# A change to a kernel

A Trainium2 kernel in raw Bass. Each change is traced through the code before it is run; then its result is given, and at the end why.

## The inputs

From the reference program:

~~~python
D_MODEL = 2048
BATCH = 1
SEQ = 256
DEPTH = 2
CHUNK = 64
QBLOCK = 128
N_A_LAYERS = DEPTH // 2
N_B_LAYERS = DEPTH - N_A_LAYERS
EXPAND = 2
W_A = EXPAND * D_MODEL
POOL_WINDOWS = (2, 4, 8, 16)
N_POOL_GROUPS = len(POOL_WINDOWS)
G_A = W_A // N_POOL_GROUPS
N_HEADS = 16
QK_NOPE = 128
QK_ROPE = 64
QK_HEAD = QK_NOPE + QK_ROPE
V_HEAD = 128
KV_LORA = 512
Q_LORA = 512
W_B = N_HEADS * V_HEAD
ROPE_THETA = 10000.0
EPS = 1e-6
DEPTH_2 = 1
HEAD_DIM = 64
A_HEADS = 16
A_KV_HEADS = 2
WINDOW = 128
BLOCK = 128
B_HEADS = 16
KV_RANK = 256
IDX_HEADS = 16
IDX_DIM = 64
TOPK_MAX = 256
NUM_BUCKETS = 32
MAX_DISTANCE = 128
D_FF = 5632
CONV_WIDTH = 3
NEG_INF = -1e30
IDX_SCALE = IDX_DIM ** -0.5 * IDX_HEADS ** -0.5
MIX_WIDTH = (A_HEADS + B_HEADS) * HEAD_DIM
A_Q = A_HEADS * HEAD_DIM
A_KV = A_KV_HEADS * HEAD_DIM
B_Q = B_HEADS * HEAD_DIM
I_Q = IDX_HEADS * IDX_DIM
IN_WIDTH = A_Q + 2 * A_KV + B_Q + KV_RANK + I_Q + IDX_DIM + IDX_HEADS
_drawn_inputs = setup_inputs
def setup_inputs(seed=0):
    out = dict(first_inputs(seed))
    for name, value in second_inputs(seed + 1).items():
        if name != "x":
            out[name + "_2"] = value
    return out
def setup_inputs(seed=0):
    import zlib
    import numpy as np
    out = dict(_drawn_inputs(seed))
    spreads = {}
    factors = {'a_norm_g': 3.294,
     'a_scale': 4.562,
     'kv_norm_g': 8.0,
     'kv_latent_g': 8.0,
     'k_norm_g': 8.0,
     'b_norm_g': 8.0,
     'b_q_latent_g': 8.0,
     'b_q_norm_g': 8.0,
     'norm_attn_2': 17.196,
     'attn_sinks_2': 64.0,
     'kv_norm_2': 64.0,
     'norm_ffn_2': 33.792,
     'conv_b_2': 62.104,
     'norm_final_2': 7.812,
     'b_mod_2': 3.54,
     'rel_bias_2': 8.0}
    for name, (base, spread) in spreads.items():
        noise = np.random.default_rng([zlib.crc32(name.encode()), seed]).standard_normal(out[name].shape)
        drawn = base * np.exp(spread * noise) if base else spread * noise
        out[name] = __import__('jax').numpy.asarray(drawn.astype(out[name].dtype))
    for name, factor in factors.items():
        out[name] = (out[name] * factor).astype(out[name].dtype)
    return out
~~~

## The kernel

This version passes the check below. Parts that the changes do not touch are left out, as marked.

~~~python
from contextlib import ExitStack, contextmanager
import numpy as np
import concourse.bass as bass
from concourse import mybir
F32 = mybir.dt.float32
F32R = mybir.dt.float32r
I32 = mybir.dt.int32
ALU = mybir.AluOpType
ACT = mybir.ActivationFunctionType
AX = mybir.AxisListType
P = 128
TOK = 256
HALVES = TOK // P
D = 2048
KD = D // P
# ... lines 16 to 23 left out
NOPE, ROPE, VD, LORA = 128, 64, 128, 512
# ... lines 25 to 42 left out
RING = 4
AHEAD = 3
SLAB_K = 2
SLAB_N = 512
SLAB = SLAB_K * SLAB_N
SC = P + TOK
V_A_NORM, V_A_SCALE, V_KV_NORM, V_KV_LAT, V_B_NORM, V_Q_LAT = 0, 16, 48, 64, 68, 84
# ... lines 50 to 52 left out
TWO_PI_A = 6.28125
TWO_PI_B = float(np.float32(np.round((2 * np.pi - TWO_PI_A) * 2 ** 21) / 2 ** 21))
TWO_PI_C = float(2 * np.pi - TWO_PI_A - TWO_PI_B)
ROUND = 1.5 * 2 ** 23
PI_CLAMP = 3.1415925
def constants():
# ... lines 59 to 72 left out
    parts["inv_freq"] = np.tile(np.float32(10000.0) ** (-np.arange(0, ROPE, 2, dtype=np.float32) / np.float32(ROPE)), 4)[:, None]
# ... lines 74 to 86 left out
    return np.ascontiguousarray(np.concatenate([a.astype(np.float32) for a in parts.values()], 1)), cols
class Count:
    def __init__(self):
        self.base, self.k, self.i, self.per = 0, 0, None, 0
    def enter(self, i, per):
        self.i, self.per, self.base, self.k = i, per, self.base + self.k, 0
    def leave(self, n):
        assert self.k == self.per, (self.k, self.per)
        self.base, self.k, self.i = self.base + n * self.per, 0, None
    def step(self, n=1):
        self.k += n
    def value(self, add=0):
        v = self.base + self.k + add
        return v if self.i is None else self.i * self.per + v
    def total(self):
        assert self.i is None
        return self.base + self.k
    def slot(self, ring):
        assert self.i is None or self.per % ring == 0
        return (self.base + self.k) % ring
    def turn(self, ring, add=0):
        v = (self.base + self.k) // ring + add
        return v if self.i is None else self.i * (self.per // ring) + v
# ... lines 110 to 117 left out
def two_block_kernel(nc, t, out, cols):
    fixed = ExitStack()
    with fixed:
        def sb(name, shape, dt=F32, scope=fixed):
            return scope.enter_context(nc.sbuf_tensor(name, shape, dt))
        def sem(name):
            return fixed.enter_context(nc.semaphore(name))
        xT = sb("xT", [P, KD, TOK])
        h_hi = sb("h_hi", [P, KD, TOK], F32R)
        h_lo = sb("h_lo", [P, KD, TOK], F32R)
# ... lines 128 to 130 left out
        tmp = [sb(f"tmp{s}", [P, 4, TOK]) for s in range(2)]
# ... lines 132 to 136 left out
        rms_inv = sb("rms_inv", [P, TOK])
# ... lines 138 to 144 left out
        cos = sb("cos", [P, TOK])
        sin = sb("sin", [P, TOK])
        def tab(name, a=0, b=None, rows=P):
            lo, hi = cols[name]
            return table[0:rows, lo + a:(hi if b is None else lo + b)]
        acc = [fixed.enter_context(nc.psum_tensor(f"acc{s}", [P, 4, TOK], F32)) for s in range(2)]
        sums = fixed.enter_context(nc.psum_tensor("sums", [P, 2, 512], F32))
        side = fixed.enter_context(nc.psum_tensor("side", [P, 2, 512], F32))
        rms_sum, lat_sum = sums[:, 0, 0:TOK], sums[:, 1, 0:TOK]
# ... lines 154 to 169 left out
        with ExitStack() as scope:
            hk_hi = sb("hk_hi", [P, KD, TOK], F32R, scope)
            hk_lo = sb("hk_lo", [P, KD, TOK], F32R, scope)
        with ExitStack() as scope:
            c_hi = sb("c_hi", [P, 4, TOK], F32R, scope)
            c_lo = sb("c_lo", [P, 4, TOK], F32R, scope)
            q_hi = sb("q_hi", [P, 4, TOK], F32R, scope)
            q_lo = sb("q_lo", [P, 4, TOK], F32R, scope)
            gate_b = sb("gate_b", [P, HEADS, TOK], F32, scope)
            kr_raw = sb("kr_raw", [P, TOK], F32, scope)
            kr_swap = sb("kr_swap", [P, TOK], F32, scope)
            kr_rot = sb("kr_rot", [P, TOK], F32, scope)
            kr_sq = sb("kr_sq", [ROPE, TOK], F32, scope)
            kq = [sb(f"kq{s}", [P, 4, TOK], F32, scope) for s in range(2)]
            qr = [sb(f"qr{s}", [P, TOK], F32, scope) for s in range(2)]
            vs = [sb(f"vs{s}", [P, HALVES, 2 * VD], F32, scope) for s in range(2)]
# ... lines 186 to 192 left out
            m_probT = sb("m_probT", [P, 2, SC], F32, scope)
            m_out = sb("m_out", [P, 2, TOK], F32, scope)
            m_max = sb("m_max", [P, 2, 2], F32, scope)
            m_neg = sb("m_neg", [P, 2, 2], F32, scope)
# ... lines 197 to 203 stand in the diff
            bias = sb("bias", [P, HEADS, TOK], F32, scope)
            kiwi = sb("kiwi", [KW, TOK], F32, scope)
            ki_dup = sb("ki_dup", [P, TOK], F32, scope)
            ka_dup = sb("ka_dup", [P, 2, TOK], F32, scope)
# ... lines 208 to 233 left out
        raw_landed = [sem(f"raw_landed{s}") for s in range(RING)]
        hi_ready = sem("hi_ready")
        lo_ready = sem("lo_ready")
        slab_used = sem("slab_used")
        acc_taken = [sem(f"acc_taken{s}") for s in range(2)]
        ident_in, table_in, vec_in, x_in, rel_in, pos_in, bias_in, bias_out, sinks_in = map(sem, (
            "ident_in", "table_in", "vec_in", "x_in", "rel_in", "pos_in", "bias_in", "bias_out", "sinks_in"))
# ... lines 241 to 248 stand in the diff
        mod_landed = [sem(f"mod_landed{s}") for s in range(2)]
        lat_sq, lat_stat, lat_std, lat_norm, lat_hi_ready, lat_lo_ready = map(sem, (
            "lat_sq", "lat_stat", "lat_std", "lat_norm", "lat_hi_ready", "lat_lo_ready"))
        angle_ready, trig_ready, kr_ready, kr_done = map(sem, ("angle_ready", "trig_ready", "kr_ready", "kr_done"))
        m_ksq, m_sq, m_swapped, m_folded, gate_ready, m_stat, m_std, m_recip, m_diag_ready, m_spread, m_kinv_ready, m_qk, m_score, m_max_ready, m_exp, m_prob_ready, \
            m_turned, m_turned_in, m_pv, m_out_ready, m_mix_hi, mix_lo = map(sem, (
                "m_ksq", "m_sq", "m_swapped", "m_folded", "gate_ready", "m_stat", "m_std", "m_recip", "m_diag_ready", "m_spread", "m_kinv_ready", "m_qk", "m_score", "m_max_ready",
                "m_exp", "m_prob_ready", "m_turned", "m_turned_in", "m_pv", "m_out_ready", "m_mix_hi", "mix_lo"))
        side_done, side_taken, bias_ready = map(sem, ("side_done", "side_taken", "bias_ready"))
        idx_dots, idx_relu, idx_added = map(sem, ("idx_dots", "idx_relu", "idx_added"))
        att = []
        for kind in ("win", "sel"):
            att.append({n: sem(f"{kind}_{n}") for n in (
                "score", "max", "exp", "inv", "prob", "turned", "turned_in", "pv", "mix_hi", "mix_lo")})
        conv_silu_ready, f_hi_ready, f_lo_ready = map(sem, ("conv_silu_ready", "f_hi_ready", "f_lo_ready"))
        fin_ready, fin_turned = sem("fin_ready"), sem("fin_turned")
        y_stored = [sem(f"y_stored{s}") for s in range(2)]
        y_copied = sem("y_copied")
        dve_step = sem("dve_step")
        mod_started = sem("mod_started")
        mod_step = sem("mod_step")
# ... lines 270 to 281 left out
        def _(sp):
# ... lines 283 to 289 left out
            def stream(w, rows, row0, col0, n=SLAB_N):
                for r in range(0, rows, SLAB_K * P):
                    load(w[bass.ds(row0 + r, SLAB_K * P), bass.ds(col0, n)], SLAB_K, n)
# ... lines 293 to 300 left out
            for row, swapped, g in ((V_KR, V_KRS, t["k_norm_g"]), (V_QR, V_QRS, t["b_q_norm_g"][0])):
                for rep in range(2):
                    sp.dma_start(rows[0][row:row + 1, rep * ROPE:(rep + 1) * ROPE], g[NOPE:QK].unsqueeze(0)).then_inc(vec_in, 16)
                    for half in range(2):
                        lo = rep * ROPE + half * (ROPE // 2)
                        frm = NOPE + (1 - half) * (ROPE // 2)
                        sp.dma_start(rows[0][swapped:swapped + 1, lo:lo + ROPE // 2],
                                     g[frm:frm + ROPE // 2].unsqueeze(0)).then_inc(vec_in, 16)
# ... lines 309 to 311 left out
            with loop(sp, GROUPS, [(slabs, 56)]) as g:
                for half in range(2):
                    stream(a_in, D, 0, g * G_A + half * SLAB_N)
                for half in range(2):
                    stream(a_in, D, 0, g * G_A + (W_A + half * SLAB_N))
                for half in range(2):
                    stream(a_group, G_A, g * G_A, half * SLAB_N)
                for m in range(4):
                    stream(a_out, G_A, g * G_A, m * SLAB_N)
            stream(t["kv_w_a"], D, 0, 0)
            load(t["kv_w_a"][:, LORA:LORA + ROPE], KD, ROPE)
            stream(t["b_w_in"][0], D, 0, 0)
            with loop(sp, 2, [(slabs, 16)]) as i:
                for m in range(2):
                    stream(t["b_w_in"][0], D, 0, i * 1024 + (m + 1) * SLAB_N)
            def pair(p):
                stream(t["kv_w_b"], LORA, 0, p * 512)
                stream(t["b_w_q_b"][0], LORA, 0, p * 384, 384)
            with loop(sp, PAIRS // 2, [(slabs, 8)]) as i:
                pair(i * 2)
                pair(i * 2 + 1)
            for w in (t["b_w_out"][0],):
                with loop(sp, 2, [(slabs, 16)]) as i:
                    for m in range(2):
                        stream(w, D, 0, i * 1024 + m * SLAB_N)
            w_in = t["w_in_2"][0]
            with loop(sp, 3, [(slabs, 16)]) as i:
                for m in range(2):
                    stream(w_in, D, 0, i * 1024 + m * SLAB_N)
            stream(w_in, D, 0, 6 * SLAB_N)
# ... lines 342 to 374 left out
        def _(gp):
            gp.wait_ge(csilu_ready, 1)
# ... lines 377 to 382 left out
            with loop(gp, 6, [(slabs, 2 * KD), (steps, 4 * KD - 2)]) as v:
                mod_load(v, 0)
                mod_load(v, 1)
                gp.wait_ge(mod_ready, v + 1)
                for j in range(2 * KD):
                    s, k = j % 2, j // 2
                    a = mod_acc[:, s * 1024:(s + 1) * 1024]
                    gp.wait_ge(mod_landed[s], slabs.turn(2, 1) * 16)
                    gp.sem_inc(mod_started, 1)
                    slabs.step()
                    if k == 0:
                        gp.tensor_scalar(a, mod_raw[s][:, :], silu_c[:, 0:1], 1.0, ALU.mult, ALU.mult).then_inc(mod_step, 1)
                        steps.step()
                    else:
                        gp.tensor_scalar(mod_raw[s][:, :], mod_raw[s][:, :], silu_c[:, k:k + 1], 1.0, ALU.mult, ALU.mult)\
                            .then_inc(mod_step, 1)
                        steps.step()
                        gp.wait_ge(mod_step, steps.value())
                        gp.tensor_tensor(a, a, mod_raw[s][:, :], ALU.add).then_inc(mod_step, 1)
                        steps.step()
# ... lines 403 to 408 stand in the diff
                                 tab(kind).unsqueeze(1).broadcast_to([P, HEADS, TOK]), ALU.add).then_inc(bias_ready, 1)
            def scale(kind):
                for p in range(TILES):
                    gp.wait_ge(att[kind]["inv"], p + 1)
                    pr, inv = prob[p % AHEAD], a_inv[p % AHEAD]
                    for half, (lo, hi) in enumerate(((0, P), (P, SC))):
                        for e in range(2):
                            last = gp.tensor_scalar(pr[:, e, lo:hi], pr[:, e, lo:hi], inv[:, half, e:e + 1], 1.0, ALU.mult, ALU.mult)
                    last.then_inc(att[kind]["prob"], 1)
            bias_mask("window_mask", 0)
# ... lines 419 to 424 stand in the diff
            def split(n):
                for _ in range(n):
                    s = slabs.slot(RING)
                    act.wait_ge(raw_landed[s], slabs.turn(RING, 1) * 16)
                    act.wait_ge(slab_used, slabs.value(1))
                    act.activation(w_hi[s][:, :], raw[s][:, :], ACT.Copy).then_inc(hi_ready, 1)
                    slabs.step()
            def split_queries(n):
                for _ in range(n):
                    s = slabs.slot(RING)
                    act.wait_ge(raw_landed[s], slabs.turn(RING, 1) * 16)
# ... lines 436 to 440 left out
            def product(n):
                done.step(n)
                act.wait_ge(slab_used, done.value(RING))
                s = macros.slot(2)
                return s
            def taken(ins):
                ins.then_inc(acc_taken[macros.slot(2)], 1)
                macros.step()
            vec_src = [
                (0, V_A_NORM, 16, t["a_norm_g"][0]), (0, V_A_SCALE, 32, t["a_scale"][0]), (0, V_KV_NORM, 16, t["kv_norm_g"]),
                (0, V_KV_LAT, 4, t["kv_latent_g"]), (0, V_B_NORM, 16, t["b_norm_g"][0]), (0, V_Q_LAT, 4, t["b_q_latent_g"][0]),
# ... lines 452 to 457 left out
            act.dma_start(pos[:, :], t["positions"][0:1, :].broadcast_to([P, TOK])).then_inc(pos_in, 16)
            def square(m, buffers=tmp):
                if m >= 2:
                    act.wait_ge(sq_summed, groups.value(-1))
                act.activation(buffers[m % 2][:, :, :], xT[:, 4 * m:4 * m + 4, :], ACT.Square).then_inc(sq_ready, 1)
                groups.step()
# ... lines 464 to 482 stand in the diff
                    norms.step()
                    act.wait_ge(norm_ready, norms.value())
                    x = tmp[j // 2 % 2][:, j % 2 * 2:j % 2 * 2 + 2, :]
                    if shift is None:
                        last = act.activation(hi[:, 2 * j:2 * j + 2, :], x, ACT.Copy)
                    else:
                        for n in range(2):
# ... lines 490 to 496 stand in the diff
            pools = Count()
            with loop(act, GROUPS, [(slabs, 56), (done, 56), (macros, 10), (pools, 2)]) as g:
                def pooled_hi(q):
                    pools.step()
                    act.wait_ge(pool_ready, pools.value())
                    act.activation(pool_hi[:, 4 * q:4 * q + 4, :], tmp[q][:, :, :], ACT.Copy).then_inc(pool_hi_ready, 1)
                def y_split(q):
                    act.wait_ge(acc_taken[macros.slot(2)], macros.turn(2, 2))
                    macros.step()
                    act.activation(y_hi[:, 4 * q:4 * q + 4, :], tmp[q][:, :, :], ACT.Copy).then_inc(y_hi_ready, 1)
                done.step(16)
# ... lines 508 to 513 left out
                for q in range(2):
                    s = product(8)
# ... lines 516 to 527 left out
            def latent(a, b):
                after_taken()
                act.activation(b[:, :, :], a[:, :, :], ACT.Square).then_inc(lat_sq, 1)
                lats.step()
            def latent_split(a, hi, k):
                act.wait_ge(lat_stat, lats.value())
                act.activation(rms_std[:, :], lat_sum, ACT.Sqrt, bias=eps[:, :], scale=1.0 / (k * P)).then_inc(lat_std, 1)
                act.wait_ge(lat_norm, lats.value())
                act.activation(hi[:, :, :], a[:, 0:k, :], ACT.Copy).then_inc(lat_hi_ready, 1)
            def swap_halves(o, x):
                for n in range(2):
                    to, x0 = n * ROPE, x[n]
# ... lines 540 to 542 left out
            h_split(hi=hk_hi)
            split(4)
            for m in range(2):
                square(m, kq)
            h_split()
# ... lines 548 to 554 stand in the diff
            after_taken()
# ... lines 556 to 566 stand in the diff
                    split_queries(2)
                done.step(8)
                after_taken()
# ... lines 570 to 580 stand in the diff
            def m_stage_k(slot):
                s = product(2)
                macros.step()
                act.wait_ge(m_pv, pairs.value(1))
                act.activation(vs[slot][:, :, :], acc[s][:, 2:4, :], ACT.Copy)
                act.activation(tmp[0][:, 0:2, :], acc[s][:, 0:2, :], ACT.Square).then_inc(m_ksq, 1)
            def m_stage_q():
                s = product(2)
                macros.step()
                act.activation(tmp[0][:, 2:4, :], acc[s][:, 0:2, :], ACT.Square)
                act.activation(qr_sq[:, :], acc[s][:, 2, :], ACT.Square).then_inc(m_sq, 1)
                return s
            def m_swap(s):
                act.wait_ge(m_qk, pairs.value(1))
                swap_halves(qr_swap, (acc[s][0:ROPE, 2, :], acc[s][ROPE:P, 2, :])).then_inc(m_swapped, 1)
# ... lines 596 to 611 left out
            def m_hi(p):
                outs.step()
                act.wait_ge(m_out_ready, outs.value())
                act.activation(h_hi[:, bass.ds(p * 2, 2), :], m_out[:, :, :], ACT.Copy).then_inc(m_mix_hi, 1)
# ... lines 616 to 675 left out
            act.activation(tmp[0][:, 0:2, :], proj[:, T_C:T_C + 2, :], ACT.Square).then_inc(lat_sq, 1)
# ... lines 677 to 686 left out
            def attention(kind):
                sm = att[kind]
                for step in range(TILES + 3):
# ... lines 690 to 695 left out
                    if step - 3 >= 0:
                        p = step - 3
                        act.wait_ge(sm["pv"], p + 1)
                        act.activation(h_hi[:, p + kind * TILES, :], sums[:, p % 2, 0:TOK], ACT.Copy).then_inc(sm["mix_hi"], 1)
# ... lines 700 to 717 left out
            for o in ([kb[:, 4 * n:4 * n + 4, :] for n in range(2)], [vb_tok[:, n, :] for n in range(2)]):
                done.step(2)
                act.wait_ge(slab_used, done.value(RING))
# ... lines 721 to 764 left out
        def _(dve):
            slabs, done, macros, norms, lats, steps = (Count() for _ in range(6))
            dve.sem_inc(lo_ready, RING)
# ... lines 768 to 771 left out
            def link(ins):
                steps.step()
                ins.then_inc(dve_step, 1)
                dve.wait_ge(dve_step, steps.value())
            def split(n):
                for _ in range(n):
                    s = slabs.slot(RING)
                    dve.wait_ge(hi_ready, slabs.value(1))
                    dve.tensor_tensor(w_lo[s][:, :], raw[s][:, :], f32(w_hi[s][:, :]), ALU.subtract).then_inc(lo_ready, 1)
                    slabs.step()
# ... lines 782 to 789 left out
            def product(n):
                done.step(n)
                dve.wait_ge(slab_used, done.value(RING))
                return macros.slot(2)
            def taken(ins):
                ins.then_inc(acc_taken[macros.slot(2)], 1)
                macros.step()
# ... lines 797 to 800 left out
            for m in range(4):
                dve.wait_ge(x_turned, m + 1)
                dve.tensor_copy(xT[:, 4 * m:4 * m + 4, :], acc[m % 2][:, :, :]).then_inc(x_ready, 1)
            split(RING)
            def norm_root():
                norms.step()
                dve.wait_ge(std_ready, norms.value())
                link(dve.reciprocal(rms_inv[:, :], rms_std[:, :]))
            def norm(gain, shift=None, inv=True, hi=h_hi, lo=h_lo):
                first = h_lows.total()
                def part(j):
                    return tmp[j // 2 % 2][:, j % 2 * 2:j % 2 * 2 + 2, :]
                def scaled(j):
                    if j >= 4:
                        dve.wait_ge(h_lo_ready, first + j - 3)
# ... lines 816 to 821 left out
                    last.then_inc(norm_ready, 1)
                def low(j):
                    h_lows.step()
                    dve.wait_ge(h_hi_ready, h_lows.value())
# ... lines 826 to 832 left out
                    last.then_inc(h_lo_ready, 1)
# ... lines 834 to 855 left out
            def take_mod(v):
# ... lines 857 to 859 left out
                dve.tensor_tensor(m, side[:, 1, 0:KD], vec[:, bass.ds(v * KD + V_BMOD, KD)], ALU.add).then_inc(mod_ready, 1)
            dve.wait_ge(table_in, 16)
            pools, ys = Count(), Count()
            with loop(dve, GROUPS, [(slabs, 56), (done, 56), (macros, 10), (pools, 2), (ys, 2), (steps, 6), (mods, 1)]) as g:
                window = (g * g * g + g * 5) // 3 + 2
                def pool(q):
# ... lines 866 to 875 left out
                    dve.scalar_tensor_tensor(tmp[q][:, :, :], tmp[q][:, :, :], table[:, bass.ds(g + cols["rwindow"][0], 1)],
                                             acc[s][:, :, :], ALU.mult, ALU.subtract).then_inc(acc_taken[s], 1)
                    dve.wait_ge(acc_taken[s], macros.turn(2, 2))
                    macros.step()
                    dve.tensor_copy(tmp[q][:, :, 0:PAD], first16[:, :, :]).then_inc(pool_ready, 1)
                def pooled_lo(q):
# ... lines 882 to 884 left out
                    dve.tensor_tensor(pool_lo[:, c, :], tmp[q][:, :, :], f32(pool_hi[:, c, :]), ALU.subtract).then_inc(pool_lo_ready, 1)
# ... lines 886 to 891 left out
                def y_low(q):
# ... lines 893 to 895 left out
                    dve.tensor_tensor(y_lo[:, c, :], tmp[q][:, :, :], f32(y_hi[:, c, :]), ALU.subtract).then_inc(y_lo_ready, 1)
# ... lines 897 to 921 left out
            norm(lambda c: col(V_KV_NORM + c), inv=False, hi=hk_hi, lo=hk_lo)
# ... lines 923 to 926 left out
            inv4 = rms_inv[:, :].unsqueeze(1).broadcast_to([P, 4, TOK])
            def latent(a, k, gain, hi, lo, src=None):
                lats.step()
                dve.wait_ge(lat_std, lats.value())
                link(dve.reciprocal(lat_inv[:, :], rms_std[:, :]))
                for n in range(k):
                    last = dve.scalar_tensor_tensor(a[:, n, :], (src or (lambda n: a[:, n, :]))(n), col(gain + n),
                                                    lat_inv[:, :], ALU.mult, ALU.mult)
                last.then_inc(lat_norm, 1)
                dve.wait_ge(lat_hi_ready, lats.value())
                dve.tensor_tensor(lo[:, :, :], a[:, 0:k, :], f32(hi[:, :, :]), ALU.subtract).then_inc(lat_lo_ready, 1)
            s = product(8)
            taken(dve.tensor_tensor(kq[0][:, :, :], acc[s][:, :, :], inv4, ALU.mult))
# ... lines 940 to 964 stand in the diff
            def rope_keys():
                dve.wait_ge(trig_ready, 1)
                link(dve.tensor_scalar(sin[:, :], sin[:, :], tab("rope_sign"), None, ALU.mult))
                dve.wait_ge(kr_ready, 1)
                dve.scalar_tensor_tensor(kr_rot[:, :], kr_raw[:, :], col(V_KR), cos[:, :], ALU.mult, ALU.mult)
                link(dve.scalar_tensor_tensor(kr_swap[:, :], kr_swap[:, :], col(V_KRS), sin[:, :], ALU.mult, ALU.mult))
                dve.tensor_tensor(kr_rot[:, :], kr_rot[:, :], kr_swap[:, :], ALU.add).then_inc(kr_done, 1)
            dve.wait_ge(line_sum, 1)
            dve.tensor_copy(lines[:, :], side[0:2 * HEADS, 1, 0:SC]).then_inc(line_ready, 1)
            for m in range(4):
# ... lines 975 to 978 left out
                    rope_angles()
                if m == 2:
                    rope_keys()
                s = product(8)
# ... lines 983 to 988 stand in the diff
                pairs.step()
                dve.wait_ge(m_swapped, pairs.value())
                s = product(2)
                dve.tensor_scalar(kq[slot][:, 2:4, :], acc[s][:, 0:2, :], col(V_QN), None, ALU.mult)
                taken(dve.scalar_tensor_tensor(qr[slot][:, :], acc[s][:, 2, :], col(V_QR), cos[:, :], ALU.mult, ALU.mult))
                link(dve.scalar_tensor_tensor(qr_swap[:, :], qr_swap[:, :], col(V_QRS), sin[:, :], ALU.mult, ALU.mult))
                dve.tensor_tensor(qr[slot][:, :], qr[slot][:, :], qr_swap[:, :], ALU.add).then_inc(m_qk, 1)
            def m_take_k(slot):
                dve.wait_ge(m_ksq, pairs.value(1))
                s = product(2)
                taken(dve.tensor_scalar(kq[slot][:, 0:2, :], acc[s][:, 0:2, :], col(V_KN), None, ALU.mult))
                sq = tmp[0][0:ROPE, 0:2, :]
                dve.tensor_tensor(sq, sq, kr_sq[:, :].unsqueeze(1).broadcast_to([ROPE, 2, TOK]), ALU.add).then_inc(m_folded, 1)
# ... lines 1002 to 1096 left out
            def attention(kind):
# ... lines 1098 to 1120 left out
                def mix_low(p):
                    dve.wait_ge(sm["mix_hi"], p + 1)
                    c = p + kind * TILES
                    dve.tensor_tensor(h_lo[:, c, :], sums[:, p % 2, 0:TOK], f32(h_hi[:, c, :]), ALU.subtract).then_inc(sm["mix_lo"], 1)
# ... lines 1125 to 1235 left out
        def _(pe):
            slabs, macros, groups, h_groups, lats = (Count() for _ in range(5))
            pe.sem_inc(slab_used, RING)
# ... lines 1239 to 1242 left out
            def w_slot(k, n):
# ... lines 1244 to 1246 left out
                pe.wait_ge(lo_ready, slabs.value(RING + 1))
# ... lines 1248 to 1253 left out
            def gemm(n_slabs, x_hi, x_lo, tiles, k=SLAB_K, n=SLAB_N, before=None, x0=0):
                a = acc[set_free()]
                for s in range(n_slabs):
                    hi, lo = w_slot(k, n)
                    if before:
                        before(s)
                    for i, (c0, rows) in enumerate(tiles):
                        o = a[0:rows, i, :]
                        for kk in range(k):
                            x = s * k + kk + x0
                            first = s == 0 and kk == 0 and i % 2 == 0
                            end = s == n_slabs - 1 and kk == k - 1 and (i % 2 == 1 or i == len(tiles) - 1)
                            mm(o, hi[:, kk, c0:c0 + rows], x_hi[:, x, :], start=first)
                            mm(o, hi[:, kk, c0:c0 + rows], x_lo[:, x, :])
                            last = mm(o, lo[:, kk, c0:c0 + rows], x_hi[:, x, :], stop=end)
                    last.then_inc(slab_used, 1)
                    slabs.step()
            four = [(i * P, P) for i in range(4)]
            def sum_squares(k_tiles, o, x, first, end):
                for n in range(k_tiles):
                    last = mm(o, ones[:, 0:P], x[:, n, :], start=first and n == 0, stop=end and n == k_tiles - 1)
                return last
            def norm_sums(buffers=tmp):
                for m in range(4):
# ... lines 1278 to 1283 stand in the diff
                return before
            pe.wait_ge(ident_in, 16)
            pe.wait_ge(x_in, 16)
            for m in range(4):
                if m >= 2:
                    pe.wait_ge(x_ready, m - 1)
                for n in range(4):
                    for half in range(HALVES):
                        c = (4 * m + n) * P
                        last = pe.transpose(acc[m % 2][:, n, half * P:(half + 1) * P], x_tok[:, half, c:c + P], ident)
                last.then_inc(x_turned, 1)
            pe.wait_ge(const_set, 1)
            norm_sums()
# ... lines 1297 to 1300 left out
            mods = Count()
            def mod_sum():
                mods.step()
                pe.wait_ge(mod_step, mods.value() * (4 * KD - 2))
                for n in range(KD):
                    last = mm(side[:, 1, n:n + 1], mod_acc[:, n * P:(n + 1) * P], ones[:, 0:1], start=n == 0, stop=n == KD - 1)
                last.then_inc(mod_summed, 1)
            pools, ys = Count(), Count()
            with loop(pe, GROUPS, [(slabs, 56), (macros, 10), (pools, 2), (ys, 2), (mods, 1)]) as g:
                for m in range(4):
                    gemm(8, h_hi, h_lo, four, before=h_ready(0))
# ... lines 1312 to 1317 left out
                for m in range(2):
                    gemm(4, pool_hi, pool_lo, four, before=pooled)
                pools.step(2)
                for m in range(4):
                    gemm(4, y_hi, y_lo, four, before=gated)
                ys.step(2)
                mod_sum()
            gemm(8, hk_hi, hk_lo, four, before=h_ready(8))
            norm_sums(kq)
            gemm(1, hk_hi, hk_lo, [(0, ROPE)], k=KD, n=ROPE)
            def latent_sum(x, k):
# ... lines 1329 to 1337 stand in the diff
            mm(side[0:2 * HEADS, 1, 0:SC], rel[:, :], tab("onehot", rows=BUCKETS), start=True, stop=True).then_inc(line_sum, 1)
# ... lines 1339 to 1348 stand in the diff
                a = acc[set_free()]
                for s in range(2):
                    hi, lo = w_slot(2, 512)
                    for e in range(2):
                        for kk in range(2):
                            x = 2 * s + kk
                            c = slice(e * (NOPE + VD), e * (NOPE + VD) + NOPE)
                            mm(a[:, e, :], hi[:, kk, c], c_hi[:, x, :], start=s == 0 and kk == 0 and e == 0)
                            mm(a[:, e, :], hi[:, kk, c], c_lo[:, x, :])
                            mm(a[:, e, :], lo[:, kk, c], c_hi[:, x, :], stop=s == 1 and kk == 1 and e == 1)
                    for half in range(HALVES):
                        o = a[:, 2 + half, :].rearrange("p (e d) -> p e d", e=2)
                        tok = slice(half * P, (half + 1) * P)
                        for kk in range(2):
# ... lines 1363 to 1365 left out
                            mm(o, c_hi[:, x, tok], v_hi, start=s == 0 and kk == 0 and half == 0)
# ... lines 1367 to 1401 left out
            def m_output(slot):
                pe.wait_ge(m_turned_in, heads.value())
                for e in range(2):
                    d = slice(e * VD, (e + 1) * VD)
                    last = weigh(sums[:, 0, e * TOK:(e + 1) * TOK], vs[slot][:, 0, d], vs[slot][:, 1, d], m_probT[:, e, :], e == 0, e == 1)
                last.then_inc(m_pv, 1)
            def m_scores(slot):
                pe.wait_ge(m_qk, pairs.value(1))
                for e in range(2):
                    for half, (lo, n) in enumerate(((0, P), (P, TOK))):
                        tok = slice(half * P, (half + 1) * P)
                        o = side[:, e, lo:lo + n]
                        mm(o, kq[slot][:, 2 + e, tok], kq[slot][:, e, 0:n], start=half == 0)
                        r = slice(e * ROPE, (e + 1) * ROPE)
                        last = mm(o, qr[slot][r, tok], kr_rot[r, 0:n], stop=half == 1)
                last.then_inc(m_score, 1)
            def m_spreads(s):
                if s == 0:
                    return
                pe.wait_ge(m_diag_ready, pairs.value())
# ... lines 1422 to 1427 stand in the diff
            m_queries(m_spreads)
            with loop(pe, PAIRS // 2 - 1, [(slabs, 8), (macros, 4), (pairs, 2), (heads, 2)]) as i:
                for a in range(2):
# ... lines 1431 to 1448 left out
                    m_output(1)
                if s == 7:
                    pe.wait_ge(mix_lo, PAIRS)
# ... lines 1452 to 1458 stand in the diff
                    gemm(8, h_hi, h_lo, four, before=h_ready(24))
            gemm(8, h_hi, h_lo, four, before=lambda s: s == 2 and latent_sum(tmp[0], 2))
            by = macros.total() - 2
            pe.wait_ge(acc_taken[by % 2], by // 2 + 2)
            pe.wait_ge(mod_ready, 7)
            for n in range(2):
                mm(side[:, 0, n * TOK:(n + 1) * TOK], tab(f"dup{n}"), proj[:, T_KA, :], start=n == 0, stop=n == 1)
# ... lines 1466 to 1469 left out
            gemm(2, h_hi, h_lo, [(0, KW)], k=8, n=KW)
            pe.wait_ge(acc_taken[(macros.total() - 1) % 2], (macros.total() - 1) // 2 + 2)
            pe.wait_ge(side_taken, 1)
            mm(side[:, 1, 0:TOK], tab("dup0", rows=HD), kiwi[0:HD, :], start=True, stop=True)
            pe.wait_ge(std_ready, 3)
# ... lines 1475 to 1524 left out
            pe.wait_ge(lat_lo_ready, 3)
# ... lines 1526 to 1550 left out
            with loop(pe, 2, [(slabs, 8), (macros, 2)]) as i:
                for m in range(2):
                    gemm(4, h_hi, h_lo, four)
            for s in range(2):
                pe.wait_ge(acc_taken[s], (macros.total() + 1 - s) // 2 + 1)
            attention(1)
            pe.wait_ge(att[1]["mix_lo"], TILES)
# ... lines 1558 to 1564 stand in the diff
                    gemm(8, h_hi, h_lo, four, before=before)
            def ff_down(a):
                ffs.step()
                pe.wait_ge(f_lo_ready, ffs.value())
                for m in range(4):
                    gemm(2, f_hi[a], f_lo[a], four)
            ff_up(h_ready(32))
            with loop(pe, FBLOCKS // 2, [(slabs, 48), (macros, 12), (ffs, 2)]) as i:
                for a in range(2):
# ... lines 1574 to 1580 stand in the diff
                pe.wait_ge(fin_ready, m + 1)
                if m >= 2:
                    pe.wait_ge(y_copied, m - 1)
                for half in range(HALVES):
                    for n in range(4):
                        last = pe.transpose(acc_banks[m % 2][:, half, n * P:(n + 1) * P], tmp[m % 2][:, n, half * P:(half + 1) * P], ident)
                last.then_inc(fin_turned, 1)
INPUTS = ("x", "positions", "a_norm_g", "a_w_in", "a_w_group", "a_scale", "a_w_out", "kv_norm_g", "kv_w_a", "kv_latent_g",
          "kv_w_b", "k_norm_g", "b_norm_g", "b_w_in", "b_q_latent_g", "b_w_q_b", "b_q_norm_g", "b_w_out", "c_2",
          "w_mod_2", "b_mod_2", "norm_attn_2", "w_in_2", "attn_sinks_2", "kv_norm_2", "w_uk_2", "w_uv_2", "rel_bias_2",
          "w_out_2", "norm_ffn_2", "w_up_2", "conv_w_2", "conv_b_2", "w_down_2", "norm_final_2")
def kernel(**inputs):
# ... lines 1593 to 1596 left out
    arrays = {name: np.ascontiguousarray(inputs[name]) for name in INPUTS}
# ... lines 1598 to 1604 left out
~~~

## The check

Each version is built for the chip and then run in the instruction-level simulator with its race detector on. The run must end, and the outputs must be finite and agree with the reference within bounds. A version can fail by a data race, a semaphore race, a deadlock, NaN or inf, wrong values, a read of memory that it has not written, or a refusal by the build. The simulator fills memory that was never written with NaN and refuses most reads of bytes that still belong to an earlier tile.

## Change 1, to the kernel above

~~~diff
--- before.py
+++ after.py
@@ -197,7 +197,7 @@
             m_sum = sb("m_sum", [P, 2, 2], F32, scope)
             m_inv = sb("m_inv", [P, 2, 2], F32, scope)
             pos = sb("pos", [P, TOK], I32, scope)
-            angle = kq[1]
+            angle = [v[:, n, :] for v in vs for n in range(2)]
         mod_scope.close()
         with ExitStack() as scope:
             proj = sb("proj", [P, PROJ, TOK], F32, scope)
@@ -241,8 +241,8 @@
         const_set, x_turned, vec_turned, vec_ready, line_sum, line_ready = map(sem, (
             "const_set", "x_turned", "vec_turned", "vec_ready", "line_sum", "line_ready"))
         x_ready = sem("x_ready")
-        sq_ready, sq_summed, std_ready, norm_ready, h_hi_ready, h_lo_ready = map(sem, (
-            "sq_ready", "sq_summed", "std_ready", "norm_ready", "h_hi_ready", "h_lo_ready"))
+        sq_ready, sq_folded, sq_summed, std_ready, norm_ready, h_hi_ready, h_lo_ready = map(sem, (
+            "sq_ready", "sq_folded", "sq_summed", "std_ready", "norm_ready", "h_hi_ready", "h_lo_ready"))
         pool_ready, pool_hi_ready, pool_lo_ready = map(sem, ("pool_ready", "pool_hi_ready", "pool_lo_ready"))
         y_hi_ready, y_lo_ready = map(sem, ("y_hi_ready", "y_lo_ready"))
         csilu_ready, mod_summed, mod_ready = map(sem, ("csilu_ready", "mod_summed", "mod_ready"))
@@ -403,6 +403,12 @@
                     gp.wait_ge(mod_step, steps.value())
                     if j + 2 < 2 * KD:
                         mod_load(v, j + 2)
+            def fold(n):
+                for m in range(2):
+                    gp.wait_ge(sq_ready, 4 * n + 2 + m)
+                    gp.tensor_tensor(tmp[0][:, :, :], tmp[0][:, :, :], tmp[1][:, :, :], ALU.add).then_inc(sq_folded, 1)
+                    gp.wait_ge(sq_folded, 2 * (n - 2) + m + 1)
+            fold(2)
             def bias_mask(kind, n):
                 gp.wait_ge(bias_in, 16 * (n + 1))
                 gp.tensor_tensor(bias[:, :, :], bias[:, :, :],
@@ -419,6 +425,8 @@
             scale(0)
             bias_mask("causal_mask", 1)
             scale(1)
+            fold(3)
+            fold(4)
         @block.scalar
         def _(act):
             slabs, done, macros, groups, lats = (Count() for _ in range(5))
@@ -464,19 +472,20 @@
             def tiles_final(m):
                 by = macros.total() - 4 + m
                 act.wait_ge(acc_taken[by % 2], by // 2 + 2)
-            def root():
-                act.wait_ge(sq_summed, groups.value())
+            sums_done, folds = Count(), Count()
+            def root(n):
+                sums_done.step(n)
+                act.wait_ge(sq_summed, sums_done.value())
                 act.activation(rms_std[:, :], rms_sum, ACT.Sqrt, bias=eps[:, :], scale=1.0 / D).then_inc(std_ready, 1)
-            def squares(first=False):
+            def squares():
                 for m in range(4):
-                    if first:
-                        act.wait_ge(x_ready, m + 1)
-                    else:
-                        tiles_final(m)
-                    square(m)
-                if first:
-                    split(RING)
-                root()
+                    tiles_final(m)
+                    if m >= 2:
+                        folds.step()
+                        act.wait_ge(sq_folded, folds.value())
+                    act.activation(tmp[min(m, 1)][:, :, :], xT[:, 4 * m:4 * m + 4, :], ACT.Square).then_inc(sq_ready, 1)
+                    groups.step()
+                root(2)
             norms = Count()
             def h_split(shift=None, hi=h_hi):
                 for j in range(KD // 2):
@@ -490,7 +499,11 @@
                             c = 2 * j + n
                             last = act.activation(hi[:, c, :], x[:, n, :], ACT.Identity, bias=mod[:, shift, c:c + 1])
                     last.then_inc(h_hi_ready, 1)
-            squares(first=True)
+            for m in range(4):
+                act.wait_ge(x_ready, m + 1)
+                square(m)
+            split(RING)
+            root(4)
             act.wait_ge(vec_ready, 1)
             act.activation(silu_c[:, :], vec[:, V_C:V_C + KD], ACT.Silu).then_inc(csilu_ready, 1)
             h_split()
@@ -548,7 +561,7 @@
             split(4)
             for m in range(2, 4):
                 square(m, kq)
-            root()
+            root(4)
             split(1)
             done.step(8 + 1 + 8)
             latent(kq[0], kq[1])
@@ -556,11 +569,11 @@
             act.activation(kr_sq[:, :], kr_raw[0:ROPE, :], ACT.Square)
             act.activation(kr_raw[ROPE:P, :], kr_raw[0:ROPE, :], ACT.Copy)
             swap_halves(kr_swap, (kr_raw, kr_raw)).then_inc(kr_ready, 1)
+            split(2)
             latent_split(kq[0], c_hi, 4)
-            split(8)
+            split(6)
             act.wait_ge(lat_lo_ready, 1)
             latent(kq[0], kq[1])
-            latent_split(kq[0], q_hi, 4)
             for m in range(4):
                 split(8 if m < 3 else 6)
                 if m == 3:
@@ -570,11 +583,12 @@
                 act.activation(gate_b[:, 4 * m:4 * m + 4, :], tmp[m % 2][:, :, :], ACT.Silu).then_inc(gate_ready, 1)
                 if m == 1:
                     act.wait_ge(angle_ready, 1)
-                    act.activation(sin[:, :], angle[:, 0, :], ACT.Sin)
-                    act.activation(cos[:, :], angle[:, 1, :], ACT.Sin).then_inc(trig_ready, 1)
+                    act.activation(sin[:, :], angle[0], ACT.Sin)
+                    act.activation(cos[:, :], angle[1], ACT.Sin).then_inc(trig_ready, 1)
             def bias_store(n):
                 h = slice(n * HEADS // 2, (n + 1) * HEADS // 2)
                 act.dma_start(bias_lines[h, :, :], lines[h, :].unsqueeze(1).broadcast_to([HEADS // 2, P, SC])).then_inc(bias_out, 16)
+            latent_split(kq[0], q_hi, 4)
             act.wait_ge(line_ready, 1)
             bias_store(0)
             pairs = Count()
@@ -940,25 +954,25 @@
             split(1)
             s = product(1)
             taken(dve.tensor_tensor(kr_raw[0:ROPE, :], acc[s][0:ROPE, 0, :], rms_inv[0:ROPE, :], ALU.mult))
+            split(2)
             latent(kq[0], 4, V_KV_LAT, c_hi, c_lo)
-            split(8)
+            split(6)
             dve.wait_ge(lat_lo_ready, 1)
             s = product(8)
             taken(dve.tensor_tensor(kq[0][:, :, :], acc[s][:, :, :], inv4, ALU.mult))
-            latent(kq[0], 4, V_Q_LAT, q_hi, q_lo)
             def rope_angles():
                 dve.wait_ge(pos_in, 16)
-                link(dve.tensor_copy(angle[:, 2, :], pos[:, :]))
-                link(dve.tensor_scalar(angle[:, 2, :], angle[:, 2, :], tab("inv_freq"), None, ALU.mult))
+                link(dve.tensor_copy(angle[2], pos[:, :]))
+                link(dve.tensor_scalar(angle[2], angle[2], tab("inv_freq"), None, ALU.mult))
                 for n, quarter in ((0, 0.0), (1, 0.25)):
-                    link(dve.tensor_scalar(angle[:, 3, :], angle[:, 2, :], float(1 / (2 * np.pi)), quarter, ALU.mult, ALU.add))
-                    link(dve.tensor_scalar(angle[:, 3, :], angle[:, 3, :], ROUND, None, ALU.add))
-                    link(dve.tensor_scalar(angle[:, 3, :], angle[:, 3, :], -ROUND, None, ALU.add))
-                    link(dve.scalar_tensor_tensor(angle[:, n, :], angle[:, 3, :], -TWO_PI_A, angle[:, 2, :], ALU.mult, ALU.add))
-                    link(dve.scalar_tensor_tensor(angle[:, n, :], angle[:, 3, :], -TWO_PI_B, angle[:, n, :], ALU.mult, ALU.add))
-                    link(dve.scalar_tensor_tensor(angle[:, n, :], angle[:, 3, :], -TWO_PI_C, angle[:, n, :], ALU.mult, ALU.add))
-                    link(dve.tensor_scalar(angle[:, n, :], angle[:, n, :], quarter * float(2 * np.pi), None, ALU.add))
-                    last = dve.tensor_scalar(angle[:, n, :], angle[:, n, :], PI_CLAMP, -PI_CLAMP, ALU.min, ALU.max)
+                    link(dve.tensor_scalar(angle[3], angle[2], float(1 / (2 * np.pi)), quarter, ALU.mult, ALU.add))
+                    link(dve.tensor_scalar(angle[3], angle[3], ROUND, None, ALU.add))
+                    link(dve.tensor_scalar(angle[3], angle[3], -ROUND, None, ALU.add))
+                    link(dve.scalar_tensor_tensor(angle[n], angle[3], -TWO_PI_A, angle[2], ALU.mult, ALU.add))
+                    link(dve.scalar_tensor_tensor(angle[n], angle[3], -TWO_PI_B, angle[n], ALU.mult, ALU.add))
+                    link(dve.scalar_tensor_tensor(angle[n], angle[3], -TWO_PI_C, angle[n], ALU.mult, ALU.add))
+                    link(dve.tensor_scalar(angle[n], angle[n], quarter * float(2 * np.pi), None, ALU.add))
+                    last = dve.tensor_scalar(angle[n], angle[n], PI_CLAMP, -PI_CLAMP, ALU.min, ALU.max)
                     if n == 0:
                         link(last)
                 last.then_inc(angle_ready, 1)
@@ -983,6 +997,7 @@
                 if m >= 2:
                     dve.wait_ge(gate_ready, m - 1)
                 taken(dve.tensor_tensor(tmp[m % 2][:, :, :], acc[s][:, :, :], inv4, ALU.mult))
+            latent(kq[0], 4, V_Q_LAT, q_hi, q_lo)
             take_mod(4)
             pairs, heads = Count(), Count()
             def m_take_q(slot):
@@ -1278,6 +1293,14 @@
                     groups.step()
                     pe.wait_ge(sq_ready, groups.value())
                     sum_squares(4, rms_sum, buffers[m % 2], m == 0, m == 3).then_inc(sq_summed, 1)
+            folds = Count()
+            def folded_sums():
+                folds.step(2)
+                groups.step(4)
+                pe.wait_ge(sq_folded, folds.value())
+                sum_squares(4, rms_sum, tmp[0], True, False).then_inc(sq_summed, 1)
+                pe.wait_ge(sq_ready, groups.value())
+                sum_squares(4, rms_sum, tmp[1], False, True).then_inc(sq_summed, 1)
             def h_ready(base):
                 def before(s):
                     pe.wait_ge(h_lo_ready, base + s + 1)
@@ -1329,9 +1352,11 @@
                 lats.step()
                 pe.wait_ge(lat_sq, lats.value())
                 sum_squares(k, lat_sum, x, True, True).then_inc(lat_stat, 1)
-            latent_sum(kq[1], 4)
-            gemm(8, h_hi, h_lo, four, before=h_ready(16))
-            latent_sum(kq[1], 4)
+            def query_latent(s):
+                h_ready(16)(s)
+                if s == 3:
+                    latent_sum(kq[1], 4)
+            gemm(8, h_hi, h_lo, four, before=query_latent)
             pe.wait_ge(rel_in, 16)
             pe.wait_ge(table_in, 16)
             pe.wait_ge(mod_ready, 5)
@@ -1339,10 +1364,11 @@
             with loop(pe, 2, [(slabs, 16), (macros, 2)]) as i:
                 for m in range(2):
                     gemm(8, h_hi, h_lo, four)
+            latent_sum(kq[1], 4)
             pe.wait_ge(line_ready, 1)
             mod_sum()
             pairs, heads = Count(), Count()
-            pe.wait_ge(lat_lo_ready, 2)
+            pe.wait_ge(lat_lo_ready, 1)
             pe.wait_ge(kr_done, 1)
             pe.wait_ge(mod_ready, 6)
             def m_keys(between=None):
@@ -1422,6 +1448,7 @@
                 mm(sums[:, 1, :], ones[:, 0:P], m_diag[:, :], start=True, stop=True).then_inc(m_spread, 1)
                 heads.step()
             m_keys()
+            pe.wait_ge(lat_lo_ready, 2)
             m_queries()
             m_keys(lambda: m_sums(first=True))
             m_scores(0)
@@ -1452,7 +1479,7 @@
             gemm(8, h_hi, h_lo, four, before=last_pair)
             for m in range(1, 4):
                 gemm(8, h_hi, h_lo, four)
-            norm_sums()
+            folded_sums()
             mod_sum()
             with loop(pe, 3, [(slabs, 16), (macros, 2)]) as i:
                 for m in range(2):
@@ -1558,7 +1585,7 @@
             with loop(pe, 2, [(slabs, 8), (macros, 2)]) as i:
                 for m in range(2):
                     gemm(4, h_hi, h_lo, four, x0=TILES)
-            norm_sums()
+            folded_sums()
             ffs = Count()
             def ff_up(before=None):
                 for m in range(2):
@@ -1574,7 +1601,7 @@
                     ff_up()
                     ff_down(a)
             ff_down(0)
-            norm_sums()
+            folded_sums()
             for s in range(2):
                 pe.wait_ge(acc_taken[s], (macros.total() + 1 - s) // 2 + 1)
             for m in range(4):
~~~

### Trace

1. Hunks in order.
 - `angle` moves from `kq[1]` to a list of four `[P,256]` slices of `vs[0]` and `vs[1]`.
 - New semaphore `sq_folded`.
 - GpSimd gets `fold(n)`, called as `fold(2)` after the mod loop and `fold(3)`, `fold(4)` after `scale(1)`.
 - ACT: `root(n)` with `sums_done`; `squares()` writes `tmp[min(m,1)]` and waits `sq_folded`; the first squares are written out; `root(4)` for the `kq` squares.
 - ACT: `split(8)` becomes `split(2)`, `latent_split`, `split(6)`; the query `latent_split` moves behind the gate loop; Sin reads `angle[0]`, `angle[1]`.
 - DVE: the same split change, the list form of `angle`, the query `latent` behind the gate loop.
 - PE: `folded_sums` replaces three `norm_sums()`; the first `latent_sum` sits at s=3 of the query gemm, the second after the gate gemms; `lat_lo_ready` is waited for at 1, then at 2 before `m_queries`.

2. Angle storage. `vs[s]` is `[P, HALVES, 2*VD]` = `[P,2,256]` fp32, so `v[:, n, :]` is `[P,256]`, the shape of `pos`, `sin` and `cos`. The list order is vs0/0, vs0/1, vs1/0, vs1/1. `angle[2]` is written from `pos` before any read, `angle[3]` from `angle[2]`, and `angle[n]` from both. Every DVE step is linked except the last, which raises `angle_ready`. ACT waits for that before Sin. The next writer of `vs` is ACT's `m_stage_k`, later on the same engine and after the same wait, so DVE's accesses are ordered.

3. Does `vs` share bytes with live data? The scope that held `hk_hi`, `hk_lo` is closed and the next starts with c_hi, c_lo, q_hi, q_lo (4 KiB each) and `gate_b` (16 KiB for 16 heads), 32 KiB in all, exactly the hk pair. `vs` lies past that, beyond `kr_raw` and `kq`. Lines 154 to 169 are left out, so an older A-phase tenant is possible; the angle writes come inside the gate loop, after DVE has taken the kv, kr and query products, all behind the A phase on PE.

4. Fold, n=2. ACT `sq_ready`: first squares 1..4, `kq` squares 5..8, then 9..12.
 - ACT m=0 writes tmp0 (9), m=1 writes tmp1 (10).
 - gp waits 4*2+2+0=10, adds, `sq_folded`=1, waits 2*0+0+1=1.
 - ACT m=2 waits 1 and overwrites tmp1 (11).
 - gp waits 11, adds, `sq_folded`=2, waits 2.
 - ACT m=3 waits 2, writes tmp1 (12).
 - PE waits `sq_folded` 2, reads tmp0; waits `sq_ready` 12, reads tmp1. Sum = m0+m1+m2, then m3.
 n=3: gp 14, 15 and folded 3, 4; PE 4 and 16. n=4: gp 18, 19 and 5, 6; PE 6 and 20. All agree. Each semaphore has one incrementing engine, so no threshold can be met by a foreign increment.

5. `sq_summed`: PE gives 4, 8, then two per fold: 10, 12, 14. ACT `sums_done` is 4, 8, 10, 12, 14. `square` still waits `groups.value(-1)`: at groups 2, 3 it asks 1, 2; at 6, 7 it asks 5, 6. These are only the first two norms, where one sum per group still holds.

6. Can the gp add collide with a later tmp write? DVE's `norm` writes tmp after `norm_root` waits `std_ready`, which follows `sq_summed`, which follows PE's `sq_folded` wait. Chain complete. The RAW between the two gp adds is covered by gp's own wait. The operands are SBUF fp32, legal for GpSimd; no PSUM is touched. The accumulation group in `rms_sum` opens with start on tmp0 and continues with tmp1, with no other matmul between in `folded_sums`.

7. Does `fold(2)` behind the mod loop make a cycle? Trip v=5 waits `mod_ready` 6. PE does the fifth `mod_sum` before `m_keys` and itself waits 6 there, so it is met before the pair phase. PE's sixth `mod_sum` stands after `folded_sums` and needs `mod_step` 372, which gp supplies in v=5 before `fold(2)`. Nothing in gp up to `fold(2)` needs `mod_ready` 7. The window mask now comes after the b_w_out squares; its use is the attention, later on DVE. `fold(3)` follows `scale(1)`, whose inputs are the selected attention, before the n=3 squares. The load lines of `bias` are left out.

8. PE pause at s=3. Splits run four slabs ahead. Before `latent`, ACT's splits reach q3 (`split(4)`, `split(4)`, `split(1)` cover kv4-7, kr and q0-2, q3). PE does q0..q2, takes slot q3, then waits `lat_sq` 1. ACT issues `latent` before `split(2)`, needing only the kv and kr products taken; DVE takes them before its own `split(2)`. `split(2)` is q4, q5 and needs q0, q1 used, which PE has done. Then `lat_stat`, `lat_std`, `lat_norm`, `lat_hi_ready` run in turn. `split(6)` is q6, q7 and L0..L3, needing q2..q7. No cycle. The h waits 17..24 are kept through `h_ready(16)(s)`.

9. `latent_sum` in the middle of the gemm writes bank `sums[:,1]`, while the gemm writes `acc`: its start does not reach the gemm's banks, per the Trainium skill's PSUM page (a first matmul clears bits only in its own bank).

10. Query latent held over the gate loop. Square goes to `kq[1]`, with `lat_sq` 2. Does anything rewrite `kq[0]` or `kq[1]` before PE's late `latent_sum`? The angle work no longer does; the gates use `tmp`. `m_take_k` and `m_take_q` come after DVE's `latent`, and slot 1 after later PE products. ACT rewrote `kq[1]` only after its `lat_stat` 1 wait. The second write of `lat_sum` follows `lat_sq` 2, behind ACT's first Sqrt read. `rms_std` is rewritten after `lat_lo_ready` 1, behind DVE's linked reciprocal. `lat_inv` is separate from `rms_inv`, so `inv4` stays valid for the gates.

11. End of that phase. PE: `latent_sum`, `line_ready`, `mod_sum`. ACT: `latent_split` before its `line_ready` wait; DVE: `latent`, then `take_mod(4)`. DVE raised `line_ready` before its gate loop, having waited for `line_sum`, which PE gives after the query gemm. `m_keys` reads only c_hi, c_lo, covered by `lat_lo_ready` 1; `m_queries` follows value 2. Every q read is thus behind q_lo, and q_hi precedes q_lo.

12. Slab totals: ACT and DVE split 2+6 in place of 8, so all ring positions stay. One more semaphore is small against the 256 on the core, of which some are reserved. `after_taken` is left out but is called in the same sequence.

13. The riskiest new access is GpSimd's in-place add on `tmp[0]` beside ACT's rewriting of `tmp[1]`; `act.wait_ge(sq_folded, folds.value())` and PE's same wait close it. Next is `kq[1]` living through the gate loop, closed by moving `angle` to `vs`. No fault is visible in the printed lines; what remains is the omitted code. The forecast is a pass.

Verdict before the run: it passes the check (chance of passing: 87 in 100).

### Result

The version passed the check.

## Why change 1 passed

A near version read memory that it had not written, or went out of bounds:

~~~text
RuntimeError: Attempt to read data for sbuf tensor hk_hi (id: 53) accessed memory that's potentially conflicting with
  - c_hi (line 122, 
~~~

From that version to this one (the hunks that bear on the fault; 5 others are left out):

~~~diff
--- before.py
+++ after.py
@@ -320,6 +320,6 @@
                     stream(a_out, G_A, g * G_A, m * SLAB_N)
             stream(t["kv_w_a"], D, 0, 0)
+            load(t["kv_w_a"][:, LORA:LORA + ROPE], KD, ROPE)
             stream(t["b_w_in"][0], D, 0, 0)
-            load(t["kv_w_a"][:, LORA:LORA + ROPE], KD, ROPE)
             with loop(sp, 2, [(slabs, 16)]) as i:
                 for m in range(2):
@@ -563,17 +563,16 @@
                 square(m, kq)
             root(4)
-            done.step(8 + 8 + 1)
+            split(1)
+            done.step(8 + 1 + 8)
             latent(kq[0], kq[1])
-            split(2)
-            latent_split(kq[0], c_hi, 4)
-            split(3)
-            latent(kq[0], kq[1])
-            split(3)
             after_taken()
             act.activation(kr_sq[:, :], kr_raw[0:ROPE, :], ACT.Square)
             act.activation(kr_raw[ROPE:P, :], kr_raw[0:ROPE, :], ACT.Copy)
             swap_halves(kr_swap, (kr_raw, kr_raw)).then_inc(kr_ready, 1)
-            split(1)
-            latent_split(kq[0], q_hi, 4)
+            split(2)
+            latent_split(kq[0], c_hi, 4)
+            split(6)
+            act.wait_ge(lat_lo_ready, 1)
+            latent(kq[0], kq[1])
             for m in range(4):
                 split(8 if m < 3 else 6)
@@ -952,28 +952,26 @@
             s = product(8)
             taken(dve.tensor_tensor(kq[0][:, :, :], acc[s][:, :, :], inv4, ALU.mult))
+            split(1)
+            s = product(1)
+            taken(dve.tensor_tensor(kr_raw[0:ROPE, :], acc[s][0:ROPE, 0, :], rms_inv[0:ROPE, :], ALU.mult))
             split(2)
             latent(kq[0], 4, V_KV_LAT, c_hi, c_lo)
-            split(3)
+            split(6)
             dve.wait_ge(lat_lo_ready, 1)
             s = product(8)
             taken(dve.tensor_tensor(kq[0][:, :, :], acc[s][:, :, :], inv4, ALU.mult))
-            split(3)
-            s = product(1)
-            taken(dve.tensor_tensor(kr_raw[0:ROPE, :], acc[s][0:ROPE, 0, :], rms_inv[0:ROPE, :], ALU.mult))
-            split(1)
-            latent(kq[0], 4, V_Q_LAT, q_hi, q_lo)
             def rope_angles():
                 dve.wait_ge(pos_in, 16)
-                link(dve.tensor_copy(angle[:, 2, :], pos[:, :]))
-                link(dve.tensor_scalar(angle[:, 2, :], angle[:, 2, :], tab("inv_freq"), None, ALU.mult))
+                link(dve.tensor_copy(angle[2], pos[:, :]))
+                link(dve.tensor_scalar(angle[2], angle[2], tab("inv_freq"), None, ALU.mult))
                 for n, quarter in ((0, 0.0), (1, 0.25)):
-                    link(dve.tensor_scalar(angle[:, 3, :], angle[:, 2, :], float(1 / (2 * np.pi)), quarter, ALU.mult, ALU.add))
-                    link(dve.tensor_scalar(angle[:, 3, :], angle[:, 3, :], ROUND, None, ALU.add))
-                    link(dve.tensor_scalar(angle[:, 3, :], angle[:, 3, :], -ROUND, None, ALU.add))
-                    link(dve.scalar_tensor_tensor(angle[:, n, :], angle[:, 3, :], -TWO_PI_A, angle[:, 2, :], ALU.mult, ALU.add))
-                    link(dve.scalar_tensor_tensor(angle[:, n, :], angle[:, 3, :], -TWO_PI_B, angle[:, n, :], ALU.mult, ALU.add))
-                    link(dve.scalar_tensor_tensor(angle[:, n, :], angle[:, 3, :], -TWO_PI_C, angle[:, n, :], ALU.mult, ALU.add))
-                    link(dve.tensor_scalar(angle[:, n, :], angle[:, n, :], quarter * float(2 * np.pi), None, ALU.add))
-                    last = dve.tensor_scalar(angle[:, n, :], angle[:, n, :], PI_CLAMP, -PI_CLAMP, ALU.min, ALU.max)
+                    link(dve.tensor_scalar(angle[3], angle[2], float(1 / (2 * np.pi)), quarter, ALU.mult, ALU.add))
+                    link(dve.tensor_scalar(angle[3], angle[3], ROUND, None, ALU.add))
+                    link(dve.tensor_scalar(angle[3], angle[3], -ROUND, None, ALU.add))
+                    link(dve.scalar_tensor_tensor(angle[n], angle[3], -TWO_PI_A, angle[2], ALU.mult, ALU.add))
+                    link(dve.scalar_tensor_tensor(angle[n], angle[3], -TWO_PI_B, angle[n], ALU.mult, ALU.add))
+                    link(dve.scalar_tensor_tensor(angle[n], angle[3], -TWO_PI_C, angle[n], ALU.mult, ALU.add))
+                    link(dve.tensor_scalar(angle[n], angle[n], quarter * float(2 * np.pi), None, ALU.add))
+                    last = dve.tensor_scalar(angle[n], angle[n], PI_CLAMP, -PI_CLAMP, ALU.min, ALU.max)
                     if n == 0:
                         link(last)
@@ -1349,4 +1348,5 @@
             gemm(8, hk_hi, hk_lo, four, before=h_ready(8))
             norm_sums(kq)
+            gemm(1, hk_hi, hk_lo, [(0, ROPE)], k=KD, n=ROPE)
             def latent_sum(x, k):
                 lats.step()
@@ -1355,9 +1355,7 @@
             def query_latent(s):
                 h_ready(16)(s)
-                if s == 4:
+                if s == 3:
                     latent_sum(kq[1], 4)
             gemm(8, h_hi, h_lo, four, before=query_latent)
-            gemm(1, hk_hi, hk_lo, [(0, ROPE)], k=KD, n=ROPE)
-            latent_sum(kq[1], 4)
             pe.wait_ge(rel_in, 16)
             pe.wait_ge(table_in, 16)
~~~

The easiest place to break is the memory shared by two scopes. `hk_hi` and `hk_lo` are freed before `c_hi` is allocated. So the 4 KiB of `c_hi` lies on live `hk_hi` bytes until the last matmul that reads `hk_hi`, the key-rope product `gemm(1, hk_hi, hk_lo, [(0, ROPE)], k=KD, n=ROPE)`.

Change 1 moves the first `latent_sum` into the query gemm, at `if s == 3:`. ACT writes `c_hi` only after `act.wait_ge(lat_stat, lats.value())`, and `lat_stat` comes from that `latent_sum`. The key-rope gemm stands before the query gemm on PE, whose matmuls, by the Trainium skill's PSUM page, complete in program order. On ACT, the `after_taken()` that guards the reads of `kr_raw`, which DVE takes from that product, also stands before `latent_split(kq[0], c_hi, 4)`; its definition is left out.

The near version issued the key-rope gemm after the query gemm, with `latent_sum` at `s == 4`. `latent_split(kq[0], c_hi, 4)` could then write `c_hi` while the gemm had still to read `hk_hi`. The message names exactly this pair, a read of `hk_hi` against `c_hi`. The rule, that most reads of bytes already written through a later tensor are refused, comes from the message and the check; the overlap comes from the code. The lines that differ move the load, the splits, the take of `kr_raw` and the gemm forward again.

On a chip. No chip run of this version is shown, and a pass in the simulator leaves that open.

The trace in hindsight. The forecast was right. Steps 8, 10 and 11 carried it: the pause at s=3, `kq` kept through the gate loop, and the split of the `lat_lo_ready` wait. The counts hold: `sq_ready` 10, 11, 14, 15, 18, 19, `sq_summed` 4, 8, 10, 12, 14, and `mod_step` 6*62 = 372. Step 3 noted that the hk pair and the new tensors are 32 KiB each, but asked only about `vs`; no step tied the write of `c_hi` to the last read of `hk_hi`. Step 12 rested on the left-out `after_taken`, step 3 on left-out lines about `vs`, and step 7 on left-out `bias` loads; the pass settles these for the simulator only.

To carry over. When a matmul or a sum is moved between phases whose scopes reuse memory, find the last reader of the freed tensor and the semaphore chain to the first writer of each tensor laid over it.
